# A change to a kernel

A Trainium2 kernel in Tile. Each change is traced through the code before it is run; then its result is given, and at the end why.

## The inputs

From the reference program:

~~~python
D_MODEL = 1024
BATCH = 1
SEQ = 256
DEPTH = 1
ATTN_HEADS = 8
HEAD_DIM = 64
ATTN_W = ATTN_HEADS * HEAD_DIM
MOBA_BLOCK = 256
MOBA_TOPK = 3
Q_CHUNK = 64
POOL_GROUPS = 4
POOL_GROUP_W = 128
POOL_W = POOL_GROUPS * POOL_GROUP_W
POOL_WINDOWS = (2, 4, 8, 16)
NUM_BUCKETS = 32
MAX_DISTANCE = 128
D_FF = 2816
CONV_W = 3
EPS = 1e-6
IN_W = 3 * ATTN_W + POOL_W + 2 * D_MODEL
DEPTH_2 = 2
N_MIXERS = 2
A_Q_HEADS = D_MODEL // HEAD_DIM
A_KV_HEADS = A_Q_HEADS // 4
A_GROUP = A_Q_HEADS // A_KV_HEADS
WINDOW = 128
B_HEADS = D_MODEL // HEAD_DIM
BLOCK = 128
REL_BUCKETS = 32
REL_MAX_DIST = 128
FORGET_BIAS_INIT = 2.0
N_A_LAYERS = (DEPTH_2 + 1) // 2
N_B_LAYERS = DEPTH_2 // 2
A_IN = (A_Q_HEADS + 2 * A_KV_HEADS) * HEAD_DIM
B_IN = 3 * B_HEADS * HEAD_DIM + B_HEADS
_drawn_inputs = setup_inputs
def setup_inputs(seed=0):
    out = dict(first_inputs(seed))
    for name, value in second_inputs(seed + 1).items():
        if name != "x":
            out[name + "_2"] = value
    return out
def setup_inputs(seed=0):
    import zlib
    import numpy as np
    out = dict(_drawn_inputs(seed))
    spreads = {}
    factors = {'ada_b': 3.575,
     'norm1_g': 8.0,
     'q_norm_g': 8.0,
     'k_norm_g': 8.0,
     'rel_bias': 8.0,
     'pool_scale': 8.0,
     'w_branch_attn': 6.409,
     'norm2_g': 8.0,
     'conv_b': 8.0,
     'norm_g_2': 7.436,
     'swa_q_g_2': 8.0,
     'swa_k_g_2': 8.0,
     'swa_sink_2': 64.0,
     'fox_b_f_2': 28.769,
     'fox_q_g_2': 8.0,
     'fox_k_g_2': 8.0}
    for name, (base, spread) in spreads.items():
        noise = np.random.default_rng([zlib.crc32(name.encode()), seed]).standard_normal(out[name].shape)
        drawn = base * np.exp(spread * noise) if base else spread * noise
        out[name] = __import__('jax').numpy.asarray(drawn.astype(out[name].dtype))
    for name, factor in factors.items():
        out[name] = (out[name] * factor).astype(out[name].dtype)
    return out
~~~

## The kernel

This version passes the check below. Parts that the changes do not touch are left out, as marked.

~~~python
from collections import deque
from contextlib import ExitStack
import numpy as np
import concourse.bass as bass
from concourse import mybir
F32 = mybir.dt.float32
F32R = mybir.dt.float32r
AF = mybir.ActivationFunctionType
ALU = mybir.AluOpType
AX = mybir.AxisListType
P = 128
S = 256
D = 1024
KT = 8
DFF = 2816
FT = 22
EPS = 1e-6
NEG = -1e30
RING = 5
UNITS = 6
POOL_WINDOWS = (2, 4, 8, 16)
_SM = [
    ("c", 8), ("c2", 8), ("adab", 48), ("adab2", 144), ("n1g", 8), ("n2g", 8), ("ng2", 48),
# ... lines 24 to 26 left out
_CS = [("ident", 128), ("flip", 128), ("tri", 256), ("mask", 256), ("inv", 64)]
_OH = 766
def _cols(spec):
    at, out = 0, {}
    for n, w in spec:
        out[n] = (at, at + w)
        at += w
    return out, at
SMC, NSM = _cols(_SM)
CSC, NCS = _cols(_CS)
class K:
    def __init__(self, ctx, tc, a, out):
        self.tc, self.nc, self.a, self.out = tc, tc.nc, a, out
        ctx.enter_context(tc.manual_schedule())
        PS = bass.MemoryType.PSUM
        ep = lambda name, bufs=1, **k: ctx.enter_context(tc.tile_pool(name=name, bufs=bufs, **k))
# ... lines 43 to 55 left out
        self.n_unit = 0
        self.used = 0
        self.ready = deque()
        self.side = deque()
        self.aux = []
        self.deferred = []
        self.credit = 0.0
        self.rate = 1.0
        self.pair = {}
        self.mods = {}
    def add_w(self, src, cols, cuts):
        self.items.append(dict(kind="w", src=src, cols=cols, cuts=cuts))
    def add_ada(self, pair, k, mode):
        self.items.append(dict(kind="ada", src=self.a["ada1" if pair < 3 else "ada2"][pair if pair < 3 else pair - 3, k],
                               cols=2048, pair=pair, k=k, mode=mode))
    def pump(self):
        while self.n_dma < len(self.items) and (self.n_dma < RING or self.items[self.n_dma - RING].get("done")):
            it = self.items[self.n_dma]
            if self.n_dma in self.hooks:
                self.hooks.pop(self.n_dma)()
            t = self.wr.tile([P, 2048], F32, name=f"w{self.n_dma}", tag="w")
            self.nc.sync.dma_start(t[:, : it["cols"]], it["src"])
            it["tile"] = t
            self.n_dma += 1
    def prep_one(self, fill=False):
        if self.n_prep >= len(self.items):
            return False
        self.pump()
        it = self.items[self.n_prep]
        if "tile" not in it:
            return False
        if it["kind"] == "ada":
            if it["mode"] == "pe" and not fill:
                return False
            self.ada(it)
            it["done"] = True
            self.n_prep += 1
            self.pump()
            return True
        if self.n_unit >= self.used + UNITS:
            return False
        j = it.setdefault("at", 0)
        lo_c, hi_c = it["cuts"][j], it["cuts"][j + 1]
        n = hi_c - lo_c
        hi = self.sp.tile([P, 1024], F32R, name=f"h{self.n_unit}", tag="uh")
        lo = self.sp.tile([P, 1024], F32R, name=f"l{self.n_unit}", tag="ul")
        src = it["tile"][:, lo_c:hi_c]
        self.nc.scalar.copy(hi[:, :n], src)
        self.nc.vector.tensor_tensor(lo[:, :n], src, hi[:, :n].bitcast(F32), op=ALU.subtract)
        self.ready.append((hi, lo, n))
        self.n_unit += 1
        it["at"] = j + 1
        if j + 2 == len(it["cuts"]):
            it["done"] = True
            self.n_prep += 1
        self.pump()
        return True
    def prep(self, n=1):
        while n and self.prep_one():
            n -= 1
    def unit(self):
        while not self.ready:
            assert self.prep_one(True), "the stream stands still"
        return self.ready.popleft()
    def tick(self):
        self.aux_step()
        self.prep_one()
        self.credit = self.credit + self.rate if self.side else 0.0
        while self.credit >= 1:
            self.credit -= 1
            self.side_step()
    def side_step(self):
        while self.side:
            try:
                next(self.side[0])
                return True
            except StopIteration:
                self.side.popleft()
        return False
    def aux_step(self):
        for g in list(self.aux):
            if next(g, self) is self:
                self.aux.remove(g)
    def flush_side(self):
        while self.aux or self.side:
            self.aux_step()
            self.side_step()
    def soon(self, g):
        if next(g, self) is not self:
            self.aux.append(g)
    def run_deferred(self):
        for f in self.deferred:
            f()
        self.deferred = []
    def sm(self, name, j=0, w=1):
        lo = SMC[name][0] + j
        return self.smt[:, lo : lo + w]
    def cs(self, name, lo=0, hi=None):
        b, e = CSC[name]
        return self.cst[:, b + lo : e if hi is None else b + hi]
    def ptile(self, tag, bufs=1, cols=512, name=None):
        return self.ps.tile([P, cols], F32, name=name or tag, tag=tag, bufs=bufs)
    def mm(self):
        t = self.ps.tile([P, 2, 512], F32, name="mm", tag="mm", bufs=2)[:, :, :S]
        return t, [t[:, 0], t[:, 1]]
    def wtile(self, shape, tag, bufs, dt=F32):
        return self.wk.tile(shape, dt, name=tag, tag=tag, bufs=bufs)
    def split(self, hi, lo, src):
        self.nc.scalar.copy(hi, src)
        self.soon(self.low(hi, lo, src))
    def low(self, hi, lo, src):
        yield
        self.nc.vector.tensor_tensor(lo, src, hi.bitcast(F32), op=ALU.subtract)
    def ada(self, it):
        nc, p, k = self.nc, it["pair"], it["k"]
        st = self.pair.setdefault(p, dict(acc=False, pe=None, part=False, n=0))
        w = it["tile"]
        block2 = p >= 3
        if it["mode"] == "pe":
            if st["pe"] is None:
                st["pe"] = self.ptile("O")
                st["first"] = True
            rep = self.crep[1 if block2 else 0]
            for g in range(4):
                nc.tensor.matmul(st["pe"][32 * g : 32 * g + 32, :], rep[:, k, :], w[:, g * 512 : g * 512 + 512],
                                 start=st["first"], stop=it["last"], skip_group_check=True)
            st["first"] = False
            if it["last"]:
                if k == 7 and not st["acc"] and not st["part"]:
                    pass
                else:
                    if st["part"]:
                        nc.vector.tensor_tensor(self.modacc, st["pe"], self.modacc, op=ALU.add)
                    else:
                        nc.vector.tensor_copy(self.modacc, st["pe"])
                    st["part"] = True
                    st["pe"] = None
        else:
            c = self.cact[:, (8 if block2 else 0) + k : (8 if block2 else 0) + k + 1]
            if st["acc"]:
                nc.vector.scalar_tensor_tensor(self.acc, w, c, self.acc, op0=ALU.mult, op1=ALU.add)
            else:
                nc.vector.tensor_scalar(self.acc, w, c, None, op0=ALU.mult)
            st["acc"] = True
        st["n"] += 1
        if st["n"] == 8:
            if it["mode"] == "pe":
                self.ada_done(p)
            else:
                self.deferred.append(lambda: self.ada_done(p))
    def ada_done(self, p):
# ... lines 207 to 219 left out
        mod = self.cp.tile([P, 16], F32, name=f"mod{p}", tag=f"mod{p}")
        bias = self.sm("adab", p * 16, 16) if p < 3 else self.sm("adab2", (p - 3) * 16, 16)
        nc.vector.tensor_tensor(mod, tr.rearrange("p (b j) -> p b j", j=32)[:, :, 0], bias, op=ALU.add)
        for i in range(2):
# ... lines 224 to 236 left out
            if what == "a":
                g32 = self.cp.tile([P, 8], F32, name=f"g32{p}", tag=f"g32{p}{i}")
# ... lines 239 to 260 left out
    def warm(self):
        self.nc.scalar.activation(self.junk, self.ones[:, :1], AF.Abs_reciprocal_sqrt)
    def rstd(self):
        nc = self.nc
        eps = 1024 * EPS
        y = self.wtile([P, S], "ny", 1)
        nc.scalar.activation(y, self.ss[:, :S], AF.Abs_reciprocal_sqrt, bias=self.eps)
        t = self.wtile([P, S], "nu", 1)
        nc.vector.scalar_tensor_tensor(t, y, -0.5, y, op0=ALU.mult, op1=ALU.mult)
        nc.vector.scalar_tensor_tensor(t, self.ss[:, :S], eps, t, op0=ALU.add, op1=ALU.mult)
        nc.vector.scalar_tensor_tensor(y, t, 1.5, y, op0=ALU.add, op1=ALU.mult)
        return y
    def norm(self, key, y):
# ... lines 274 to 277 left out
        for n in range(KT + 1):
            if n < KT:
                t = self.wtile([P, S], "nt", 3)
                nc.vector.scalar_tensor_tensor(t, self.x[n], a[:, n : n + 1], y, op0=ALU.mult, op1=ALU.mult)
                hh = self.hp.tile([P, S], F32R, name=f"hh{n}", tag=f"hh{n}")
                nc.scalar.activation(hh, t, AF.Identity, bias=b[:, n : n + 1])
                ts.append((t, hh))
            if n:
                t, hh = ts[n - 1]
                hl = self.hp.tile([P, S], F32R, name=f"hl{n - 1}", tag=f"hl{n - 1}")
                nc.vector.scalar_tensor_tensor(hl, t, b[:, n - 1 : n], hh.bitcast(F32), op0=ALU.add, op1=ALU.subtract)
                self.h.append((hh, hl))
    def ws(self, outs, xs, start=True, stop=True, wide=256, unit=None):
        hi, lo, n = unit or self.unit()
        rows = n // wide
        assert rows == len(xs)
        for r in range(rows):
            xh, xl = xs[r]
            for j, o in enumerate(outs):
                c = r * wide + j * P
                a, z = start and r == 0, stop and r == rows - 1
                self.nc.tensor.matmul(o, hi[:, c : c + P], xh, start=a, stop=False)
                self.nc.tensor.matmul(o, hi[:, c : c + P], xl, start=False, stop=False)
                self.nc.tensor.matmul(o, lo[:, c : c + P], xh, start=False, stop=z)
            if r == rows - 1:
                self.used += 1
            self.tick()
    def xs(self, outs, xs, start=True, stop=True):
        hi, lo, n = self.unit()
        rows = n // 256
        for r in range(rows):
            xh, xl = xs[r]
            wh, wl = hi[:, r * 256 : r * 256 + 256], lo[:, r * 256 : r * 256 + 256]
            for j, o in enumerate(outs):
                t = slice(j * P, j * P + P)
                a, z = start and r == 0, stop and r == rows - 1
                self.nc.tensor.matmul(o, xh[:, t], wh, start=a, stop=False)
                self.nc.tensor.matmul(o, xh[:, t], wl, start=False, stop=False)
                self.nc.tensor.matmul(o, xl[:, t], wh, start=False, stop=z)
            if r == rows - 1:
                self.used += 1
            self.tick()
    def proj(self, how):
        self.run_deferred()
        both, outs = self.mm()
        how(outs, self.h[:4], stop=False)
        how(outs, self.h[4:], start=False)
        return both
    def ffn(self, gate, after, conv=False):
        nc = self.nc
        ar = [self.ar.tile([P, 8, 2, S], F32R, name=f"g{i}", tag=f"ar{i}") for i in range(3)]
        gh = lambda i: (ar[i // 8][:, i % 8, 0, :], ar[i // 8][:, i % 8, 1, :])
# ... lines 330 to 350 left out
        for j in range(4):
            _, outs = self.mm()
            us = [4, 4, 4, 4, 3, 3]
            at = 0
            for n, u in enumerate(us):
                if n % 2 == 0:
                    self.run_deferred()
                self.ws(outs, [gh(at + q) for q in range(u)], start=n == 0, stop=n == 5)
                at += u
            if j == 3:
                self.fill(2)
            self.resid(outs, j, gate)
            after(j)
    def resid(self, outs, j, gate):
        g = self.mods[gate]
        for i in range(2):
            n = 2 * j + i
            self.nc.vector.scalar_tensor_tensor(self.x[n], outs[i], g[:, n : n + 1], self.x[n], op0=ALU.mult, op1=ALU.add)
    def to_norm(self, key):
        def f(j):
            if j == 2:
                self.warm()
            self.square(2 * j)
            self.square(2 * j + 1)
            if j == 3:
                self.norm(key, self.rstd())
                self.fill(9)
        return f
    def to_out(self, j):
        for n in (2 * j, 2 * j + 1):
            self.nc.sync.dma_start(self.out[n * P : n * P + P, :], self.x[n])
    def fill(self, n=4):
        while n and self.n_prep < len(self.items) and self.items[self.n_prep]["kind"] == "ada" and self.items[self.n_prep]["mode"] == "pe":
            if not self.prep_one(True):
                break
            n -= 1
    def qk(self, both, dst, gains, then=None, by="ident"):
        nc = self.nc
        sq = self.wtile([P, 2, 256], "sq", 2)
        nc.scalar.activation(sq, both, AF.Square)
        r = self.wtile([P, 8], "r8", 2)
        nc.vector.tensor_reduce(r, sq.rearrange("p t (h d) -> p (t h) d", d=64), axis=AX.X, op=ALU.add)
        nc.vector.tensor_scalar(r, r, 64 * EPS, None, op0=ALU.add)
        nc.gpsimd.tensor_tensor(r, r, self.mhalf, op=ALU.pow)
        yield
        yield
        yield
        qn = self.wtile([P, 2, 256], "qn", 2)
        for t in range(2):
            nc.vector.tensor_tensor(qn[:, t].rearrange("p (h d) -> p h d", d=64), both[:, t].rearrange("p (h d) -> p h d", d=64),
                                    r[:, 4 * t : 4 * t + 4].unsqueeze(2).broadcast_to([P, 4, 64]), op=ALU.mult)
        yield
        yield
        ps = self.ptile("T")
        for j in range(2):
            for t in range(2):
                nc.tensor.transpose(ps[:, j * 256 + t * P : j * 256 + t * P + P], qn[:, t, j * P : j * P + P], self.cs(by))
        for d, g in zip(dst, gains):
            nc.scalar.activation(d, ps.rearrange("p (j s) -> p j s", j=2), AF.Identity, scale=g)
        if then is not None:
            then()
    def heads(self, pairs):
        prev = None
        for pr in pairs + [None]:
            if pr is not None:
                self.scores(pr)
                yield
            if prev is not None:
                for i in range(2):
                    self.turn(prev, i)
                    yield
                self.values(prev)
                yield
            prev = pr
    def scores(self, pr):
        nc = self.nc
        pr["s"] = []
        for i in range(2):
            ps = self.ptile("S", 2)
            nc.tensor.matmul(ps[:, 0:128], pr["qT"][:, 0:128], pr["kz"][i][:, 0:128], start=True, stop=True, skip_group_check=True)
            nc.tensor.matmul(ps[:, 128:384], pr["qT"][:, 128:256], pr["kz"][i], start=True, stop=True, skip_group_check=True)
            pr["s"].append(ps)
        pr["p"] = []
        for i in range(2):
            ps = pr["s"][i]
            b0, b1 = pr["bias"][i]()
            p = self.wtile([P, 384], "p", 4)
            st = self.wtile([P, 6], "st", 4)
            nm, den = st[:, 0:2], st[:, 2:4]
            sink = pr.get("sink")
            init = 3e38 if sink is None else self.nsink[:, sink[i] : sink[i] + 1]
            nc.vector.tensor_tensor_reduce(p[:, 0:128], ps[:, 0:128], b0, -1.0, init, ALU.add, ALU.min, nm[:, 0:1])
            nc.vector.tensor_tensor_reduce(p[:, 128:384], ps[:, 128:384], b1, -1.0, init, ALU.add, ALU.min, nm[:, 1:2])
            if sink is not None:
                nc.vector.tensor_scalar(st[:, 4:6], nm, self.sm("sink", sink[i]), None, op0=ALU.add)
                nc.scalar.activation(st[:, 4:6], st[:, 4:6], AF.Exp)
            nc.scalar.activation(p[:, 0:128], p[:, 0:128], AF.Exp, bias=nm[:, 0:1], scale=-1.0, accum_out=den[:, 0:1])
            nc.scalar.activation(p[:, 128:384], p[:, 128:384], AF.Exp, bias=nm[:, 1:2], scale=-1.0, accum_out=den[:, 1:2])
            pr["p"].append((p, st))
        for p, st in pr["p"]:
            den = st[:, 2:4]
            if pr.get("sink") is not None:
                nc.vector.tensor_tensor(den, den, st[:, 4:6], op=ALU.add)
            nc.vector.reciprocal(den, den)
            nc.vector.tensor_scalar(p[:, 0:128], p[:, 0:128], den[:, 0:1], None, op0=ALU.mult)
            nc.vector.tensor_scalar(p[:, 128:384], p[:, 128:384], den[:, 1:2], None, op0=ALU.mult)
    def turn(self, pr, i):
        nc = self.nc
        p = pr["p"][i][0]
        ps = self.ptile("T")
        for j in range(3):
            nc.tensor.transpose(ps[:, j * P : j * P + P], p[:, j * P : j * P + P], self.cs(pr["by"]))
        pt = self.wtile([P, 384], "pt", 2)
        nc.scalar.copy(pt, ps[:, :384])
        pr.setdefault("pt", []).append(pt)
    def values(self, pr):
        nc = self.nc
        o = self.ptile("O")
        for i in range(2):
            nc.tensor.matmul(o[64 * i : 64 * i + 64, 0:256], pr["v"][i][:, 0], pr["pt"][i][:, 0:256],
                             start=True, stop=False, skip_group_check=True)
        for i in range(2):
            nc.tensor.matmul(o[64 * i : 64 * i + 64, 128:256], pr["v"][i][:, 1], pr["pt"][i][:, 256:384],
                             start=False, stop=True, skip_group_check=True)
        self.split(*pr["dst"], o[:, :S])
    def toeplitz(self, rel, rows, oh, name):
        nc = self.nc
        h = rel.shape[-1]
        ps = self.ptile("T")
        nc.tensor.matmul(ps[:h, :383], rel[:33], oh[:33], start=True, stop=True)
        t = self.wtile([P, 384], "pt", 2)
        nc.vector.tensor_copy(t[:h, :383], ps[:h, :383])
        scr = self.dr.tile([h, 383], F32, name=name)
        nc.gpsimd.dma_start(scr, t[:h, :383])
        return scr
    def load_bias(self, dst, scr, h):
        s = scr[:]
        self.nc.gpsimd.dma_start(dst, bass.AP(tensor=s.tensor, offset=s.offset, ap=[[1, P], [383, h], [1, S]]))
    def setup(self):
        nc, a = self.nc, self.a
        cp = self.cp
        self.smt = cp.tile([P, NSM], F32, name="smt")
        nc.sync.dma_start(self.smt, a["small"])
        self.x = []
        xt = self.xp.tile([P, KT, S], F32, name="xt")
        nc.sync.dma_start(xt, a["x"])
        self.x = [xt[:, n, :] for n in range(KT)]
        self.cst = cp.tile([P, NCS], F32, name="cst")
        self.ones = cp.tile([P, P], F32, name="ones")
        nc.vector.memset(self.ones, 1.0)
        self.mhalf = cp.tile([P, 8], F32, name="mhalf")
        nc.vector.memset(self.mhalf, -0.5)
        self.eps = cp.tile([P, 1], F32, name="eps")
        nc.vector.memset(self.eps, 1024 * EPS)
        self.junk = cp.tile([P, 1], F32, name="junk")
        self.acc = cp.tile([P, 2048], F32, name="acc")
        self.modacc = cp.tile([P, 512], F32, name="modacc")
        self.cact = cp.tile([P, 16], F32, name="cact")
        nc.scalar.activation(self.cact, self.sm("c", 0, 16), AF.Silu)
        self.crep = []
        for i in range(2):
            t = cp.tile([P, 8, 32], F32, name=f"crep{i}")
            nc.vector.tensor_copy(t, self.cact[:, 8 * i : 8 * i + 8].unsqueeze(2).broadcast_to([P, 8, 32]))
            self.crep.append(t)
        self.nsink = cp.tile([P, 16], F32, name="nsink")
        nc.vector.tensor_scalar(self.nsink, self.sm("sink", 0, 16), -1.0, None, op0=ALU.mult)
        self.kg = {}
        for n in ("kg", "skg", "fkg"):
            t = cp.tile([P, 2], F32, name=f"{n}2")
# ... lines 520 to 524 left out
    def load_consts(self):
        nc = self.nc
        nc.sync.dma_start(self.cst, self.a["consts"])
        self.oh = self.ar.tile([P, _OH], F32, name="oh", tag="ar0")
        nc.sync.dma_start(self.oh[:33], self.a["onehot"])
    def biases(self):
        self.scr1 = self.toeplitz(self.sm("rb", 0, 8), 33, self.oh[:, 0:383], "scr1")
        self.scr2 = self.toeplitz(self.sm("rb2", 0, 16), 33, self.oh[:, 383:766], "scr2")
    def block1_mixer(self, key, gate, after):
        nc = self.nc
        ar1 = self.ar.tile([P, 16, S], F32R, name="b1b", tag="ar1")
        at = [(ar1[:, 2 * i], ar1[:, 2 * i + 1]) for i in range(4)]
        pl = [(ar1[:, 8 + 2 * i], ar1[:, 9 + 2 * i]) for i in range(4)]
        ar2 = self.ar.tile([P, 16, S], F32, name="b1c", tag="ar2")
        for g in range(2):
# ... lines 540 to 544 left out
            if g == 0:
                self.biases()
                ar0 = self.ar.tile([P, 16, S], F32, name="b1a", tag="ar0")
# ... lines 548 to 551 left out
            for j in range(2):
                hs = [4 * g + 2 * j + s for s in range(2)]
                pairs.append(dict(
                    qT=qT[:, j], kz=[kz[s][:, j] for s in range(2)],
                    v=[v[:, :, (2 * j + s) * 64 : (2 * j + s) * 64 + 64] for s in range(2)],
                    bias=[lambda h=h: (bt[:, h, 128:256], bt[:, h, 0:256]) for h in hs],
                    dst=at[2 * g + j], by="flip"))
            self.side.append(self.heads(pairs))
        ext = [self.wtile([P, 384], "d", 2)[:, : 16 + S] for i in range(2)]
        for e in ext:
            nc.vector.memset(e[:, :16], 0.0)
        for i in range(2):
            outs = self.proj(self.ws)
            self.soon(self.pool(outs, i, ext, pl))
        self.rate = 1.0
# ... lines 567 to 575 left out
        mt = self.ar.tile([P, 2, 8, S], F32R, name="b1m", tag="ar2")
        m = [(mt[:, 0, i], mt[:, 1, i]) for i in range(8)]
        for ch in range(2):
            for src, gt in ((at, sga), (pl, sgp)):
                for np_ in range(2):
                    self.run_deferred()
                    both, outs = self.mm()
                    self.ws(outs, src)
                    n = slice(ch * 4 + np_ * 2, ch * 4 + np_ * 2 + 2)
                    nc.vector.tensor_tensor(gt[:, n], both, gt[:, n], op=ALU.mult)
                    if gt is sgp:
                        nc.vector.tensor_tensor(sga[:, n], sga[:, n], sgp[:, n], op=ALU.add)
                        self.split(mt[:, 0, n], mt[:, 1, n], sga[:, n])
        self.mix_out(m, gate, after)
    def pool(self, outs, i, ext, pl):
        nc = self.nc
        for j in range(2):
            g = 2 * i + j
            w = POOL_WINDOWS[g]
            pt = self.wtile([P, S], "nt", 3)
            nc.scalar.copy(pt, outs[:, j])
            nc.scalar.copy(ext[0][:, 16:], outs[:, j])
            cur, d = 0, 1
            while d < w:
                nc.vector.tensor_tensor(ext[1 - cur][:, 16:], ext[cur][:, 16:], ext[cur][:, 16 - d : 16 - d + S], op=ALU.add)
                cur, d = 1 - cur, 2 * d
            e = ext[cur]
            z = self.wtile([P, S], "ny", 1)
            nc.vector.scalar_tensor_tensor(z, e[:, 16:], 1.0 / w, pt, op0=ALU.mult, op1=ALU.subtract)
            f = self.wtile([P, 16], "f16", 2)
            nc.vector.tensor_tensor(f, e[:, 16:32], self.cs("inv", 16 * g, 16 * g + 16), op=ALU.mult)
            nc.vector.tensor_tensor(z[:, :16], f, pt[:, :16], op=ALU.subtract)
            yield
            yield
            yield
            ps = self.ptile("T")
            nc.tensor.matmul(ps[:, :S], self.sm("poolw", 128 * g, 128), z, start=True, stop=True)
            t = self.wtile([P, S], "nu", 1)
            nc.scalar.activation(t, ps[:, :S], AF.Identity, scale=self.sm("psc", g))
            self.split(*pl[g], t)
            yield
    def tokens(self, v):
        self.nc.scalar.copy(v, self.proj(self.xs))
    def mix_out(self, at, gate, after):
        self.rate = 1.0
        self.run_deferred()
        us, outs = [], []
        for i in range(2):
            outs.append(self.mm()[1])
            us.append([self.unit() for _ in range(3)])
            self.ws(outs[i], at[:4], stop=False, unit=us[i][0])
            self.ws(outs[i], at[4:6], start=False, stop=False, unit=us[i][1])
        self.flush_side()
        for i in range(2):
            self.ws(outs[i], at[6:], start=False, unit=us[i][2])
            self.resid(outs[i], i, gate)
            after(i)
        for j in (2, 3):
            self.run_deferred()
            _, o = self.mm()
            self.ws(o, at[:4], stop=False)
            self.ws(o, at[4:6], start=False, stop=False)
            self.ws(o, at[6:], start=False)
            if j == 3:
                self.fill(2)
            self.resid(o, j, gate)
            after(j)
    def swa_mixer(self, gate, after):
        bt = self.ar.tile([P, 16, S], F32, name="swab", tag="ar0")
        self.load_bias(bt, self.scr2, 16)
        ar1 = self.ar.tile([P, 16, S], F32R, name="swaa", tag="ar1")
        at = [(ar1[:, 2 * i], ar1[:, 2 * i + 1]) for i in range(8)]
        ar2 = self.ar.tile([P, 16, S], F32, name="swac", tag="ar2")
        kz = [ar2[:, 2 * s : 2 * s + 2] for s in range(2)]
        v = ar2[:, 4:6]
        self.rate = 1.0
        self.soon(self.qk(self.proj(self.xs), kz, [self.kg["skg"][:, s : s + 1] for s in range(2)]))
        self.tokens(v)
        for i in range(4):
            qT = ar2[:, 6 + 2 * (i % 2) : 8 + 2 * (i % 2)]
            pairs = []
            for j in range(2):
                hs = [8 * (i // 2) + 4 * s + 2 * (i % 2) + j for s in range(2)]
                kv = [2 * (i // 2) + s for s in range(2)]
                pairs.append(dict(
                    qT=qT[:, j], kz=[kz[s][:, i // 2] for s in range(2)],
                    v=[v[:, :, u * 64 : u * 64 + 64] for u in kv],
                    bias=[lambda h=h: (bt[:, h, 128:256], bt[:, h, 0:256]) for h in hs],
                    sink=hs, dst=at[2 * i + j], by="flip"))
            self.soon(self.qk(self.proj(self.xs), [qT], [self.sm("sqg")], by="flip",
                              then=lambda pairs=pairs: self.side.append(self.heads(pairs))))
        self.mix_out(at, gate, after)
    def fox_gates(self, o, fb, fq):
        nc = self.nc
        x = self.wtile([P, S], "ny", 1)[:16]
        nc.scalar.activation(x, o[:16], AF.Identity, bias=self.sm("fb")[:16])
        e = self.wtile([P, S], "nu", 1)[:16]
        nc.vector.scalar_tensor_tensor(e, x, -1.0, x, op0=ALU.mult, op1=ALU.max)
        nc.scalar.activation(e, e, AF.Exp, scale=-1.0)
        nc.scalar.activation(e, e, AF.Ln, bias=self.ones[:16, :1])
        yield
        nc.vector.scalar_tensor_tensor(x, x, 0.0, e, op0=ALU.min, op1=ALU.subtract)
        yield
        ps = self.ptile("T")
        for t in range(2):
            nc.tensor.transpose(ps[:, 16 * t : 16 * t + 16], x[:, t * P : t * P + P], self.cs("ident", 0, 16)[:16])
        lf = self.wtile([P, 2, 16], "lf", 1)
        nc.vector.tensor_copy(lf, ps[:, :32].rearrange("p (t h) -> p t h", t=2))
        yield
        tri = self.cs("tri")
        ps = self.ptile("T")
        nc.tensor.matmul(ps[:16, :S], lf[:, 0], tri, start=True, stop=False, skip_group_check=True)
        nc.tensor.matmul(ps[:16, P:S], lf[:, 1], tri[:, :P], start=False, stop=True, skip_group_check=True)
        nf = self.wtile([P, S], "nt", 3)[:16]
        nc.vector.tensor_scalar(nf, ps[:16, :S], -1.0, None, op0=ALU.mult)
        scr = self.dr.tile([16, S], F32, name="scrf")
        nc.gpsimd.dma_start(scr, nf)
        s = scr[:]
        nc.gpsimd.dma_start(fb, bass.AP(tensor=s.tensor, offset=s.offset, ap=[[0, P], [S, 16], [1, S]]))
        yield
        ps = self.ptile("T")
        nc.tensor.matmul(ps[:, 0:16], tri[:, :P], lf[:, 0], start=True, stop=True, skip_group_check=True)
        nc.tensor.matmul(ps[:, 16:32], self.ones, lf[:, 0], start=True, stop=False, skip_group_check=True)
        nc.tensor.matmul(ps[:, 16:32], tri[:, :P], lf[:, 1], start=False, stop=True, skip_group_check=True)
        nc.vector.tensor_copy(fq, ps[:, :32].rearrange("p (t h) -> p t h", t=2))
    def fox_bias(self, h, fb, fq):
        nc = self.nc
        d = self.wtile([P, 384], "d", 2)
        mask = self.cs("mask")
        nc.vector.scalar_tensor_tensor(d[:, 0:128], fb[:, h, 0:128], fq[:, 0, h : h + 1], mask[:, 128:256], op0=ALU.add, op1=ALU.add)
        nc.vector.scalar_tensor_tensor(d[:, 128:384], fb[:, h], fq[:, 1, h : h + 1], mask, op0=ALU.add, op1=ALU.add)
        return d[:, 0:128], d[:, 128:384]
    def fox_mixer(self, gate, after):
        fb = self.ar.tile([P, 16, S], F32, name="foxb", tag="ar0")
        ar1 = self.ar.tile([P, 16, S], F32R, name="foxa", tag="ar1")
        at = [(ar1[:, 2 * i], ar1[:, 2 * i + 1]) for i in range(8)]
        ar2 = self.ar.tile([P, 16, S], F32, name="foxc", tag="ar2")
        fq = self.wtile([P, 2, 16], "fq", 1)
        self.run_deferred()
        o = self.mm()[1][0]
        self.ws([o], self.h, wide=P)
        self.soon(self.fox_gates(o, fb, fq))
        for g in range(4):
            b = 8 * (g % 2)
            qT, v = ar2[:, b : b + 2], ar2[:, b + 6 : b + 8]
            kz = [ar2[:, b + 2 + 2 * s : b + 4 + 2 * s] for s in range(2)]
            self.rate = 0.5
            self.soon(self.qk(self.proj(self.xs), [qT], [self.sm("fqg")]))
            self.soon(self.qk(self.proj(self.xs), kz, [self.kg["fkg"][:, s : s + 1] for s in range(2)]))
            self.tokens(v)
            pairs = []
            for j in range(2):
                hs = [4 * g + 2 * j + s for s in range(2)]
                pairs.append(dict(
                    qT=qT[:, j], kz=[kz[s][:, j] for s in range(2)],
                    v=[v[:, :, (2 * j + s) * 64 : (2 * j + s) * 64 + 64] for s in range(2)],
                    bias=[lambda h=h: self.fox_bias(h, fb, fq) for h in hs],
                    dst=at[2 * g + j], by="ident"))
            self.side.append(self.heads(pairs))
        self.mix_out(at, gate, after)
FULL = [0, 1024, 2048]
OUT = [0, 1024, 1536, 2048]
def stream(k, a):
    def up(t):
        return [(t[i], 2048, FULL) for i in range(FT)]
    def down(t):
        return [(t[j, :, lo * 256 : hi * 256], (hi - lo) * 256, [0, (hi - lo) * 128, (hi - lo) * 256])
                for j in range(4) for lo, hi in ((0, 8), (8, 16), (16, 22))]
    def whole(t, n, cuts=FULL):
        return [(t[i], cuts[-1], cuts) for i in range(n)]
    br = [(a[n][c], 2048, FULL) for c in range(2) for n in ("wba", "wbp")]
    phases = [
        (whole(a["w_in"], 16) + br + whole(a["w_out"], 4, OUT), 16, 23),
        (up(a["w_up"]) + down(a["w_down"]), 9, 20),
        (up(a["w13"][0]) + down(a["w2"][0]), 18, 31),
        (whole(a["swa_in"], 6) + whole(a["swa_out"], 4, OUT), 7, 7),
        (up(a["w13"][1]) + down(a["w2"][1]), 16, 25),
        (up(a["w13"][2]) + down(a["w2"][2]), 17, 33),
        ([(a["fox_f"], 1024, [0, 1024])] + whole(a["fox_in"], 12) + whole(a["fox_out"], 4, OUT), 5, 11),
        (up(a["w13"][3]) + down(a["w2"][3]), 0, 0),
    ]
    todo = deque((p, q) for p in range(1, 12) for q in range(8))
    for q in range(8):
        k.add_ada(0, q, "pe")
    for i, (ws, n, by) in enumerate(phases):
        cluster = 0 if i == 0 else min(5, n)
        first = 2 if i == 0 else 4
        rest = n - cluster
        at = {}
        for r in range(rest):
            c = first + int(r * (by - first) / rest)
            at[c] = at.get(c, 0) + 1
        for c, w in enumerate(ws):
            if c == 3:
                for _ in range(cluster):
                    k.add_ada(*todo.popleft(), "pe")
            for _ in range(at.get(c, 0)):
                k.add_ada(*todo.popleft(), "ve")
            k.add_w(*w)
    assert not todo
    its = k.items
    for i, it in enumerate(its):
        if it["kind"] == "ada":
            nx = its[i + 1] if i + 1 < len(its) else {}
            it["last"] = not (nx.get("kind") == "ada" and nx["mode"] == it["mode"] and nx["pair"] == it["pair"])
# ... lines 781 to 793 left out
        for _ in range(7):
# ... lines 795 to 821 left out
def _bucket(dist):
    n = np.maximum(dist, 0)
    nf = np.maximum(n, 1).astype(np.float32)
    large = 16 + (np.log(nf / np.float32(16)) / np.float32(np.log(8.0)) * np.float32(16)).astype(np.int32)
    return np.where(n < 16, n, np.minimum(large, 31))
def _lay(i):
    f = lambda n: np.asarray(i[n])
    vec = lambda v: v.reshape(-1, P).T
    rep = lambda v: np.tile(v.reshape(-1), 2).reshape(P, 1)
    def cols(w):
        r, n = w.shape
        return np.ascontiguousarray(w.reshape(r // P, P, n // 256, 256).transpose(2, 1, 0, 3)).reshape(n // 256, P, r * 2)
    def up(w):
        return np.ascontiguousarray(w.reshape(8, P, 2, FT, P).transpose(3, 1, 0, 2, 4)).reshape(FT, P, 2048)
    def branch(w):
        return np.ascontiguousarray(w.reshape(4, P, 2, 2, 256).transpose(2, 1, 3, 0, 4)).reshape(2, P, 2048)
    def ada(w):
        v = w.shape[1] // D
        return w.reshape(8, P, v // 2, 2, 8, 4, 32).transpose(2, 0, 1, 5, 3, 4, 6)
# ... lines 841 to 843 left out
    w = f("ada_w_2")
    a["ada2"] = np.ascontiguousarray(ada(np.concatenate([w[0], w[1]], axis=1))).reshape(9, 8, P, 2048)
    w = f("w_in")[0]
    order = [w[:, 512 * s + 256 * g : 512 * s + 256 * g + 256] for g in range(2) for s in range(3)]
    a["w_in"] = cols(np.concatenate(order + [w[:, 1536:]], axis=1))
    a["wba"], a["wbp"] = branch(f("w_branch_attn")[0]), branch(f("w_branch_pool")[0])
    a["w_out"] = cols(f("w_out")[0])
    a["w_up"], a["w_down"] = up(f("w_up")[0]), cols(f("w_down")[0])
    w = f("ffn_w13_2")
    a["w13"] = np.stack([up(w[l, j]) for l in range(2) for j in range(2)])
    w = f("ffn_w2_2")
    a["w2"] = np.stack([cols(w[l, j]) for l in range(2) for j in range(2)])
    heads = [8 * (q // 2) + 4 * s + 2 * (q % 2) + j for q in range(4) for j in range(2) for s in range(2)]
    w = f("swa_w_in_2")[0]
    q = w[:, :D].reshape(D, 16, 64)[:, heads].reshape(D, D)
    a["swa_in"] = cols(np.concatenate([w[:, D:], q], axis=1))
    a["swa_out"] = cols(f("swa_w_out_2")[0].reshape(16, 64, D)[heads].reshape(D, D))
    w = f("fox_w_in_2")[0]
    a["fox_f"] = np.zeros((P, 8, P), np.float32)
    a["fox_f"][:, :, :16] = w[:, 3 * D :].reshape(8, P, 16).transpose(1, 0, 2)
    a["fox_f"] = a["fox_f"].reshape(P, 1024)
    a["fox_in"] = cols(np.concatenate([w[:, D * s + 256 * g : D * s + 256 * g + 256] for g in range(4) for s in range(3)], axis=1))
    a["fox_out"] = cols(f("fox_w_out_2")[0])
    sm = np.zeros((P, NSM), np.float32)
    def put(n, v):
        lo, hi = SMC[n]
        sm[: v.shape[0], lo:hi] = v
    put("c", vec(f("c")[0]))
    put("c2", vec(f("c_2")[0]))
# ... lines 873 to 894 left out
        lo, hi = CSC[n]
# ... lines 896 to 904 left out
def kernel(**inputs):
    import concourse.bacc as _bacc
    import concourse.tile as _tile
    from concourse.bass_utils import run_bass_kernel_spmd as _run
    nc = _bacc.Bacc("TRN2", target_bir_lowering=False, num_devices=1)
    lay = _lay(inputs)
    a = {n: nc.dram_tensor(f"in_{n}", v.shape, F32, kind="ExternalInput").ap() for n, v in lay.items()}
    out = nc.dram_tensor("out_0_dram", (D, S), F32, kind="ExternalOutput").ap()
    with _tile.TileContext(nc) as tc:
        body(tc, a, out)
    r = _run(nc, [{f"in_{n}": v for n, v in lay.items()}], core_ids=[0])
    return np.ascontiguousarray(r.results[0]["out_0_dram"].T).reshape(1, S, D)
~~~

## The check

Each version is built for the chip and then run in the instruction-level simulator with its race detector on. The run must end, and the outputs must be finite and agree with the reference within bounds. A version can fail by a data race, a semaphore race, a deadlock, NaN or inf, wrong values, a read of memory that it has not written, or a refusal by the build. The simulator fills memory that was never written with NaN and refuses most reads of bytes that still belong to an earlier tile. Tile gives a tile its slot at its first write; tiles of one tag take their slots in the order in which the code first writes them, while other ready work may be reordered; a deadlock over slots is found when the kernel is built. The race detector takes semaphore waits and drains, with what follows from them, as order. Queue order serves between TensorE's matmuls and transposes, except in the row-tile case below; on another engine it does not order a compute instruction's write after an earlier compute instruction's read, whatever the distance. It also counts as data races, when nothing orders them, two engines on one PSUM bank and 32-partition quadrant, reads included; two matmuls from different row tiles of one tiling mode into one bank and quadrant; and two Pool instructions in which different Q7 cores both read or both write the same 16 partitions, the cores being counted from each operand's start partition. A wait on an engine's compute instruction covers its earlier compute instructions. Most reads of SBUF or PSUM bytes last written under another tensor's name are refused, padding included.

## Change 1, to the kernel above

~~~diff
--- before.py
+++ after.py
@@ -16,8 +16,8 @@
 FT = 22
 EPS = 1e-6
 NEG = -1e30
-RING = 5
-UNITS = 6
+RING = 6
+UNITS = 5
 POOL_WINDOWS = (2, 4, 8, 16)
 _SM = [
     ("c", 8), ("c2", 8), ("adab", 48), ("adab2", 144), ("n1g", 8), ("n2g", 8), ("ng2", 48),
@@ -60,6 +60,7 @@
         self.aux = []
         self.deferred = []
         self.credit = 0.0
+        self.quiet = False
         self.rate = 1.0
         self.pair = {}
         self.mods = {}
@@ -119,7 +120,8 @@
         return self.ready.popleft()
     def tick(self):
         self.aux_step()
-        self.prep_one()
+        if not self.quiet:
+            self.prep_one()
         self.credit = self.credit + self.rate if self.side else 0.0
         while self.credit >= 1:
             self.credit -= 1
@@ -287,20 +289,20 @@
                 hl = self.hp.tile([P, S], F32R, name=f"hl{n - 1}", tag=f"hl{n - 1}")
                 nc.vector.scalar_tensor_tensor(hl, t, b[:, n - 1 : n], hh.bitcast(F32), op0=ALU.add, op1=ALU.subtract)
                 self.h.append((hh, hl))
-    def ws(self, outs, xs, start=True, stop=True, wide=256, unit=None):
+    def ws(self, outs, xs, start=True, stop=True, wide=256, unit=None, base=0, used=1):
         hi, lo, n = unit or self.unit()
         rows = n // wide
         assert rows == len(xs)
         for r in range(rows):
             xh, xl = xs[r]
             for j, o in enumerate(outs):
-                c = r * wide + j * P
+                c = r * wide + base + j * P
                 a, z = start and r == 0, stop and r == rows - 1
                 self.nc.tensor.matmul(o, hi[:, c : c + P], xh, start=a, stop=False)
                 self.nc.tensor.matmul(o, hi[:, c : c + P], xl, start=False, stop=False)
                 self.nc.tensor.matmul(o, lo[:, c : c + P], xh, start=False, stop=z)
             if r == rows - 1:
-                self.used += 1
+                self.used += used
             self.tick()
     def xs(self, outs, xs, start=True, stop=True):
         hi, lo, n = self.unit()
@@ -355,15 +357,15 @@
             for n, u in enumerate(us):
                 if n % 2 == 0:
                     self.run_deferred()
-                self.ws(outs, [gh(at + q) for q in range(u)], start=n == 0, stop=n == 5)
+                xs = [gh(at + q) for q in range(u)]
                 at += u
-            if j == 3:
-                self.fill(2)
-            self.resid(outs, j, gate)
-            after(j)
-    def resid(self, outs, j, gate):
+                if n < 5:
+                    self.ws(outs, xs, start=n == 0, stop=False)
+                else:
+                    self.finish(outs, xs, j, gate, after)
+    def resid(self, outs, j, gate, only=None):
         g = self.mods[gate]
-        for i in range(2):
+        for i in range(2) if only is None else (only,):
             n = 2 * j + i
             self.nc.vector.scalar_tensor_tensor(self.x[n], outs[i], g[:, n : n + 1], self.x[n], op0=ALU.mult, op1=ALU.add)
     def to_norm(self, key):
@@ -399,6 +401,8 @@
         for t in range(2):
             nc.vector.tensor_tensor(qn[:, t].rearrange("p (h d) -> p h d", d=64), both[:, t].rearrange("p (h d) -> p h d", d=64),
                                     r[:, 4 * t : 4 * t + 4].unsqueeze(2).broadcast_to([P, 4, 64]), op=ALU.mult)
+        yield
+        yield
         yield
         yield
         ps = self.ptile("T")
@@ -619,27 +623,37 @@
     def mix_out(self, at, gate, after):
         self.rate = 1.0
         self.run_deferred()
-        us, outs = [], []
+        outs = []
         for i in range(2):
             outs.append(self.mm()[1])
-            us.append([self.unit() for _ in range(3)])
-            self.ws(outs[i], at[:4], stop=False, unit=us[i][0])
-            self.ws(outs[i], at[4:6], start=False, stop=False, unit=us[i][1])
+            self.ws(outs[i], at[0:3], stop=False)
+            self.ws(outs[i], at[3:6], start=False, stop=False)
         self.flush_side()
+        hi, lo, n = self.unit()
         for i in range(2):
-            self.ws(outs[i], at[6:], start=False, unit=us[i][2])
+            c = slice(512 * i, 512 * i + 512)
+            self.ws(outs[i], at[6:], start=False, unit=(hi[:, c], lo[:, c], 512), used=i)
             self.resid(outs[i], i, gate)
             after(i)
         for j in (2, 3):
             self.run_deferred()
             _, o = self.mm()
             self.ws(o, at[:4], stop=False)
-            self.ws(o, at[4:6], start=False, stop=False)
-            self.ws(o, at[6:], start=False)
-            if j == 3:
-                self.fill(2)
-            self.resid(o, j, gate)
-            after(j)
+            self.finish(o, at[4:], j, gate, after)
+    def finish(self, outs, xs, j, gate, after):
+        if j < 3:
+            self.ws(outs, xs, start=False)
+            self.resid(outs, j, gate)
+        else:
+            u = self.unit()
+            self.quiet = True
+            for i in range(2):
+                self.ws(outs[i : i + 1], xs, start=False, unit=u, wide=256, base=i * P, used=i)
+                if i == 1:
+                    self.fill(2)
+                self.resid(outs, j, gate, i)
+            self.quiet = False
+        after(j)
     def swa_mixer(self, gate, after):
         bt = self.ar.tile([P, 16, S], F32, name="swab", tag="ar0")
         self.load_bias(bt, self.scr2, 16)
@@ -734,33 +748,32 @@
             self.side.append(self.heads(pairs))
         self.mix_out(at, gate, after)
 FULL = [0, 1024, 2048]
-OUT = [0, 1024, 1536, 2048]
 def stream(k, a):
     def up(t):
         return [(t[i], 2048, FULL) for i in range(FT)]
     def down(t):
         return [(t[j, :, lo * 256 : hi * 256], (hi - lo) * 256, [0, (hi - lo) * 128, (hi - lo) * 256])
                 for j in range(4) for lo, hi in ((0, 8), (8, 16), (16, 22))]
-    def whole(t, n, cuts=FULL):
-        return [(t[i], cuts[-1], cuts) for i in range(n)]
+    def whole(t, n):
+        return [(t[i], 2048, FULL) for i in range(n)]
+    def out(t):
+        first = [(t[0][:, c : c + 1536], 1536, [0, 768, 1536]) for c in (0, 1536)] + [(t[0][:, 3072:], 1024, [0, 1024])]
+        return first + [(t[1][:, c : c + 2048], 2048, FULL) for c in (0, 2048)]
     br = [(a[n][c], 2048, FULL) for c in range(2) for n in ("wba", "wbp")]
     phases = [
-        (whole(a["w_in"], 16) + br + whole(a["w_out"], 4, OUT), 16, 23),
-        (up(a["w_up"]) + down(a["w_down"]), 9, 20),
-        (up(a["w13"][0]) + down(a["w2"][0]), 18, 31),
-        (whole(a["swa_in"], 6) + whole(a["swa_out"], 4, OUT), 7, 7),
-        (up(a["w13"][1]) + down(a["w2"][1]), 16, 25),
-        (up(a["w13"][2]) + down(a["w2"][2]), 17, 33),
-        ([(a["fox_f"], 1024, [0, 1024])] + whole(a["fox_in"], 12) + whole(a["fox_out"], 4, OUT), 5, 11),
-        (up(a["w13"][3]) + down(a["w2"][3]), 0, 0),
+        (whole(a["w_in"], 16) + br + out(a["w_out"]), 0, 16, 6, 22),
+        (up(a["w_up"]) + down(a["w_down"]), 5, 4, 22, 29),
+        (up(a["w13"][0]) + down(a["w2"][0]), 5, 13, 4, 31),
+        (whole(a["swa_in"], 6) + out(a["swa_out"]), 5, 2, 6, 8),
+        (up(a["w13"][1]) + down(a["w2"][1]), 5, 11, 4, 25),
+        (up(a["w13"][2]) + down(a["w2"][2]), 5, 12, 4, 33),
+        ([(a["fox_f"], 1024, [0, 1024])] + whole(a["fox_in"], 12) + out(a["fox_out"]), 5, 0, 4, 11),
+        (up(a["w13"][3]) + down(a["w2"][3]), 0, 0, 0, 0),
     ]
     todo = deque((p, q) for p in range(1, 12) for q in range(8))
     for q in range(8):
         k.add_ada(0, q, "pe")
-    for i, (ws, n, by) in enumerate(phases):
-        cluster = 0 if i == 0 else min(5, n)
-        first = 2 if i == 0 else 4
-        rest = n - cluster
+    for ws, cluster, rest, first, by in phases:
         at = {}
         for r in range(rest):
             c = first + int(r * (by - first) / rest)
@@ -831,6 +844,11 @@
     def cols(w):
         r, n = w.shape
         return np.ascontiguousarray(w.reshape(r // P, P, n // 256, 256).transpose(2, 1, 0, 3)).reshape(n // 256, P, r * 2)
+    def out(w):
+        a = w.reshape(8, P, 4, 256)
+        c = lambda j, lo, hi: a[lo:hi, :, j].transpose(1, 0, 2).reshape(P, -1)
+        first = [c(0, 0, 6), c(1, 0, 6), c(0, 6, 8), c(1, 6, 8)]
+        return np.stack([np.concatenate(first, 1), np.concatenate([c(2, 0, 8), c(3, 0, 8)], 1)])
     def up(w):
         return np.ascontiguousarray(w.reshape(8, P, 2, FT, P).transpose(3, 1, 0, 2, 4)).reshape(FT, P, 2048)
     def branch(w):
@@ -847,7 +865,7 @@
     order = [w[:, 512 * s + 256 * g : 512 * s + 256 * g + 256] for g in range(2) for s in range(3)]
     a["w_in"] = cols(np.concatenate(order + [w[:, 1536:]], axis=1))
     a["wba"], a["wbp"] = branch(f("w_branch_attn")[0]), branch(f("w_branch_pool")[0])
-    a["w_out"] = cols(f("w_out")[0])
+    a["w_out"] = out(f("w_out")[0])
     a["w_up"], a["w_down"] = up(f("w_up")[0]), cols(f("w_down")[0])
     w = f("ffn_w13_2")
     a["w13"] = np.stack([up(w[l, j]) for l in range(2) for j in range(2)])
@@ -857,13 +875,13 @@
     w = f("swa_w_in_2")[0]
     q = w[:, :D].reshape(D, 16, 64)[:, heads].reshape(D, D)
     a["swa_in"] = cols(np.concatenate([w[:, D:], q], axis=1))
-    a["swa_out"] = cols(f("swa_w_out_2")[0].reshape(16, 64, D)[heads].reshape(D, D))
+    a["swa_out"] = out(f("swa_w_out_2")[0].reshape(16, 64, D)[heads].reshape(D, D))
     w = f("fox_w_in_2")[0]
     a["fox_f"] = np.zeros((P, 8, P), np.float32)
     a["fox_f"][:, :, :16] = w[:, 3 * D :].reshape(8, P, 16).transpose(1, 0, 2)
     a["fox_f"] = a["fox_f"].reshape(P, 1024)
     a["fox_in"] = cols(np.concatenate([w[:, D * s + 256 * g : D * s + 256 * g + 256] for g in range(4) for s in range(3)], axis=1))
-    a["fox_out"] = cols(f("fox_w_out_2")[0])
+    a["fox_out"] = out(f("fox_w_out_2")[0])
     sm = np.zeros((P, NSM), np.float32)
     def put(n, v):
         lo, hi = SMC[n]
~~~

### Trace

1. The diff in order.
   - `RING` goes 5→6 and `UNITS` 6→5.
   - `quiet` gates `prep_one` in `tick`.
   - `ws` gains `base` and `used`.
   - The last ffn down unit goes through `finish`; `resid` gains `only`.
   - `qk` gets two more `yield`s before its "T" transposes.
   - `mix_out` reads `at[0:3]`, `at[3:6]`, then one shared unit for `at[6:]`; j=2,3 use `finish`.
   - `OUT` goes; `out` lays out the w_out tensors in `stream` and `_lay`; the phase table is explicit.

2. Layout. `first` has 1536+1536+512+512 = 4096 columns, and the second row 2048+2048. `stream` cuts row 0 into 1536, 1536 and 1024. The units are 768, 768 (three rows each), twice, then 1024. `ws(outs[i], at[0:3])` has rows = 768//256 = 3, as does `at[3:6]`. The shared unit splits at 512: rows 6,7 of column block 0, then of block 1, with 512//256 = 2 = len(at[6:]). Blocks 2 and 3 give 4+4 rows. Each shape agrees.

3. Unit accounting. The shared unit uses `used=i`, so it is counted only after its second use. In `finish` with j=3 the same holds, and `quiet` stops `prep_one`. Could a new unit take the slot early? `if self.n_unit >= self.used + UNITS` closes that. With `base=i * P`, c = r*256 + i*128, which picks the right half. `outs[0]` and `outs[1]` are separate 2 KiB banks of the `mm` tile, so `resid` on bank 0 does not meet the matmuls into bank 1.

4. Space. A ring tile is 2048*4 = 8 KiB and a unit pair is 2*1024*4 = 8 KiB. If the pools in the omitted `__init__` follow the constants, the sum is unchanged.

5. Ada counts: 16+9+18+7+16+17+5+0 = 88 = 11*8, so `assert not todo` holds. Pair and mode assignments are unchanged; positions move.

6. The `yield`s set when `then()` appends `heads`. The question is whether `mix_out` still reads each `at[n]` after the code has written it. The tightest place is `swa_mixer`, where no projection stands between the last `qk` and `mix_out`. Let tick 0 be the end of the i=0 query projection. Each later projection is two units of four rows, 8 ticks, so `soon(qk)` for i happens at tick 8i, and `mix_out` starts after tick 24.

7. Old `qk`: 3+2 = 5 yields. `soon` runs to the first, ticks 1 to 4 reach the fifth, and tick 5 runs the transposes, the activation and `then()`. New `qk`: 3+4 = 7 yields, so `then()` runs in tick 8i+7. `tick` calls `aux_step` before its credit loop, and `rate` is 1.0, so the first `heads` step falls in that same tick.

8. `heads` steps for two pairs: scores, scores, turn, turn, values (pair 0), turn, turn, values (pair 1). Pair 0's values are step 5 and pair 1's are step 8. Eight steps fill eight ticks; on the next tick `StopIteration` pops and the following generator proceeds. There is no backlog and no catching up. Now:
   - i=1: at[2] at tick 8+11 = 19, at[3] at 22.
   - i=2: at[4] at tick 16+11 = 27, at[5] at tick 16+14 = 30.
   
   `split` writes hi in that tick; `low` follows at the next `aux_step`, so at[5]'s lo comes in tick 31.

9. Reads in the new `mix_out`, i=0. `self.ws(outs[i], at[0:3], stop=False)` has three rows, ticks 25, 26, 27. `self.ws(outs[i], at[3:6], ...)`: row 0 reads at[3], then tick 28; row 1 reads at[4], then tick 29; row 2 reads at[5], then tick 30. at[3] and at[4] (lo in tick 28) are in time. at[5] is not: its matmuls are issued after tick 29, while hi is written in tick 30 and lo in 31.

10. Could anything advance the side queue earlier? `run_deferred` and `unit` do not tick, and `flush_side` stands after both i passes. The same count on the old code: at[5] hi in tick 16+12 = 28, lo in 29; `at[:4]` took ticks 25 to 28, at[4] was followed by tick 29, then at[5] was read. That fitted exactly, with no spare tick. The new cut keeps the read at the same place, and the two added yields move the write two ticks later.

11. What the early read meets: `ar1` is tile "swaa", tag "ar1", and at[5] is `ar1[:, 10]` and `ar1[:, 11]`. The tile got its slot at the write of at[0]. Blocks 10 and 11 have no earlier write under that name; the slot's bytes come from the preceding ffn's `name=f"g{i}", tag=f"ar{i}"`. Tile draws no dependency to a write that the code issues later, and `manual_schedule` is entered. The matmul therefore reads another tile's data, which the simulator refuses.

12. Earlier work: block 1's mix reads `m`. Its last split covers m[6], m[7] and the one before m[4], m[5], a whole four-row unit earlier, so m[5] is ready. Fox runs `rate` 0.5 with 24 ticks per group; group 2's eight steps take 16 ticks, so its at[5] is ready.

13. A further place: with UNITS 5, `finish` leaves at most four next-phase units prepared. Item 2 is unfinished, so `fill(9)` meets kind "w" and does nothing. In the fifth phase the "pe" cluster then waits for an empty `ready`. If the omitted ffn loop runs one `proj` per item, ticks of that projection process pair 7 q7 (deferring `ada_done(7)`), units 8 and 9, then pair 8 q0, which overwrites `self.acc` before the next `run_deferred`. That would give wrong modulation, but it depends on unseen lines and comes after the swa layer.

14. Weighing: the at[5] read in the swa `mix_out` follows from printed counts, holds on every schedule because it is issue order, and comes before the possible `acc` clobber. The forecast is a refused read of bytes still holding an earlier tile's data.

Verdict before the run: it reads memory that it has not written, or goes out of bounds (chance of passing: 6 in 100).

### Result

The version read memory that it had not written, or went out of bounds.

~~~text
RuntimeError: Attempt to read data for sbuf tensor swaa_6835 (id: 842) accessed memory that's potentially conflicting with
  - g1_4588 (line 330, 
~~~

## Trying a fix

Steps 9 to 11 found it: `swaa` is the "ar1" tile holding at[5], `g1` the ffn tile printed under line 330; the message is cut there. The repair must delay reading at[3:6] while keeping both yields. Step 13's `self.acc` overwrite, likely in phases five and six, is closed too.

~~~diff
--- before.py
+++ after.py
@@ -198,4 +198,5 @@
                 nc.vector.scalar_tensor_tensor(self.acc, w, c, self.acc, op0=ALU.mult, op1=ALU.add)
             else:
+                self.run_deferred()
                 nc.vector.tensor_scalar(self.acc, w, c, None, op0=ALU.mult)
             st["acc"] = True
@@ -628,4 +629,5 @@
             outs.append(self.mm()[1])
             self.ws(outs[i], at[0:3], stop=False)
+        for i in range(2):
             self.ws(outs[i], at[3:6], start=False, stop=False)
         self.flush_side()
@@ -848,5 +850,5 @@
         a = w.reshape(8, P, 4, 256)
         c = lambda j, lo, hi: a[lo:hi, :, j].transpose(1, 0, 2).reshape(P, -1)
-        first = [c(0, 0, 6), c(1, 0, 6), c(0, 6, 8), c(1, 6, 8)]
+        first = [c(j, lo, lo + 3) for lo in (0, 3) for j in (0, 1)] + [c(0, 6, 8), c(1, 6, 8)]
         return np.stack([np.concatenate(first, 1), np.concatenate([c(2, 0, 8), c(3, 0, 8)], 1)])
     def up(w):
~~~

Both at[0:3] passes fill ticks 25 to 30, so at[5] is read after tick 32, past its low part in tick 31. The 768-column pieces swap to match. The second `mm` tile is first written just after tick 27, where the last `qk` reads its old slot, with no tick spare. `run_deferred` now settles a finished pair before `self.acc` restarts; unseen lines of `ada_done` are the main risk, though pe mode already calls it mid-projection. Chance of passing: 77 in 100.

The patched version passed the check.

The run confirms that the regrouped reads and swapped 768-column pieces build, run and agree; it did not test the `self.run_deferred()` hunk alone, whose need rests on left-out ffn lines, and nothing was run on a chip. It cures the fault, keeping both `yield`s but leaving `at[5]` one spare tick by count. "The repair must delay reading" is too strong: bringing the write forward would also do. No further place shows.

## Why change 1 failed

The rule that decides is the check's refusal of bytes that still belong to an earlier tile. The dependencies that Tile draws from accesses follow the order in which the code issues instructions, so Tile adds no wait that ties a matmul to a write issued after it. `at[5]` was protected before the change only by the tick count, with nothing to spare. That `at[5]` is the slice follows from the count; the message names only the tile.

A chip would be harmed: by issue order the matmul takes leftover ffn values, and Tile adds no wait for a write issued later (not run).

The trace in hindsight. The forecast was right. Step 9 decided it, on the tick counts of steps 6 to 8, and step 10's account of the passing kernel also holds. The result closes the doubt whether anything advanced the side queue earlier. Step 4 rested on the left-out pools, and the build got past space. Step 13's overwrite of `self.acc` before `ada_done(7)` rested on left-out ffn lines, and no run has shown it. The patched version guards against it, because `ada` now calls `self.run_deferred()` before a new pair first writes `self.acc`.

To carry over. When a change adds `yield`s to a generator that produces tiles by tick count, recount the tick of each write, lo half included, against the tick at which the consumer issues its read; a schedule that fitted with no spare tick breaks.
